# A change to a kernel

A Trainium2 kernel in Tile. Each change is traced through the code before it is run; then its result is given, and at the end why.

## The inputs

From the reference program:

~~~python
D_MODEL = 1024
BATCH = 1
SEQ = 128
DEPTH = 1
DEC_BATCH = 1
DEC_SEQ = 512
PAST_LEN = 128
GRID_W = 64
D_HYENA = 1024
N_HEADS = 16
HEAD_DIM = 64
D_ATTN = N_HEADS * HEAD_DIM
WIN_ROWS_MAX = 8
WIN_COLS = 16
FILTER_EMB = 33
FILTER_BANDS = (FILTER_EMB - 1) // 2
FILTER_HIDDEN = 64
DECAY_TARGET = 1e-2
FAST_DECAY_PCT = 0.3
SLOW_DECAY_PCT = 1.5
MIN_DECAY = math.log(DECAY_TARGET) / SLOW_DECAY_PCT
MAX_DECAY = math.log(DECAY_TARGET) / FAST_DECAY_PCT
DECAY_SHIFT = 0.05
LN_EPS = 1e-5
ALPHA = (2.0 * DEPTH) ** 0.25
BETA = (8.0 * DEPTH) ** -0.25
D_IN = 4 * D_HYENA + 4 * D_ATTN + 2 * D_MODEL
NEG_INF = -1e30
kernel_name = "hyena_natten_gated_deepnorm_step"
_drawn_inputs = setup_inputs
def setup_inputs(seed: int = 0) -> dict:
    key = jax.random.key(seed)
    ks = jax.random.split(key, 24)
    def nrm(k, shape, s):
        return jax.random.normal(k, shape, jnp.float32) * s
    return {
        "x_prompt": nrm(ks[0], (BATCH, SEQ, D_MODEL), 1.0),
        "x_sample": nrm(ks[1], (DEC_BATCH, DEC_SEQ, D_MODEL), 1.0),
        "c": nrm(ks[2], (DEC_BATCH, D_MODEL), 1.0),
        "cache_k": nrm(ks[3], (DEC_BATCH, DEPTH, PAST_LEN, N_HEADS, HEAD_DIM), 1.0),
        "cache_v": nrm(ks[4], (DEC_BATCH, DEPTH, PAST_LEN, N_HEADS, HEAD_DIM), 1.0),
        "c_ctx": nrm(ks[5], (D_MODEL,), 1.0),
        "w_ada": nrm(ks[6], (DEPTH, D_MODEL, 3 * D_MODEL), 0.5 * D_MODEL ** -0.5),
        "b_ada": nrm(ks[7], (DEPTH, 3 * D_MODEL), 0.02),
        "w_in": nrm(ks[8], (DEPTH, D_MODEL, D_IN), D_MODEL ** -0.5),
        "conv_w": nrm(ks[9], (DEPTH, 3, 3 * D_HYENA), 0.5),
        "conv_b": nrm(ks[10], (DEPTH, 3 * D_HYENA), 0.02),
        "filt_w1": nrm(ks[11], (DEPTH, FILTER_EMB, FILTER_HIDDEN), FILTER_EMB ** -0.5),
        "filt_b1": nrm(ks[12], (DEPTH, FILTER_HIDDEN), 0.1),
        "filt_w2": nrm(ks[13], (DEPTH, FILTER_HIDDEN, FILTER_HIDDEN), FILTER_HIDDEN ** -0.5),
        "filt_b2": nrm(ks[14], (DEPTH, FILTER_HIDDEN), 0.1),
        "filt_w3": nrm(ks[15], (DEPTH, FILTER_HIDDEN, 2 * D_HYENA), 0.1 * FILTER_HIDDEN ** -0.5),
        "filt_freq": 1.0 + nrm(ks[16], (DEPTH, 2, FILTER_HIDDEN), 0.1),
        "hyena_d": nrm(ks[17], (DEPTH, D_HYENA), 0.5),
        "rpb": nrm(ks[18], (DEPTH, N_HEADS, 2 * WIN_ROWS_MAX - 1, 2 * WIN_COLS - 1), 0.1),
        "w_bh": nrm(ks[19], (DEPTH, D_HYENA, D_MODEL), BETA * D_HYENA ** -0.5),
        "w_ba": nrm(ks[20], (DEPTH, D_ATTN, D_MODEL), BETA * D_ATTN ** -0.5),
        "w_out": nrm(ks[21], (DEPTH, D_MODEL, D_MODEL), BETA * D_MODEL ** -0.5),
        "ln_g": 1.0 + nrm(ks[22], (DEPTH, D_MODEL), 0.01),
        "ln_b": nrm(ks[23], (DEPTH, D_MODEL), 0.01),
    }
def setup_inputs(seed=0):
    import zlib
    import numpy as np
    out = dict(_drawn_inputs(seed))
    spreads = {}
    factors = {'c': 2.863,
     'cache_k': 8.0,
     'cache_v': 8.0,
     'conv_w': 3.017,
     'conv_b': 8.0,
     'filt_w1': 4.364,
     'filt_b1': 8.0,
     'filt_w2': 4.569,
     'filt_b2': 8.0,
     'filt_w3': 4.2,
     'filt_freq': 8.0,
     'hyena_d': 4.01,
     'rpb': 8.0,
     'w_bh': 3.058,
     'w_ba': 4.928,
     'w_out': 2.879,
     'ln_g': 5.65,
     'ln_b': 5.817}
    for name, (base, spread) in spreads.items():
        noise = np.random.default_rng([zlib.crc32(name.encode()), seed]).standard_normal(out[name].shape)
        drawn = base * np.exp(spread * noise) if base else spread * noise
        out[name] = __import__('jax').numpy.asarray(drawn.astype(out[name].dtype))
    for name, factor in factors.items():
        out[name] = (out[name] * factor).astype(out[name].dtype)
    return out
~~~

## The kernel

This version passes the check below. Parts that the changes do not touch are left out, as marked.

~~~python
import math
from contextlib import ExitStack
import numpy as np
import concourse.bass as bass
import concourse.tile as tile
from concourse import mybir
from concourse._compat import with_exitstack
F32 = mybir.dt.float32
F32R = mybir.dt.float32r
AF = mybir.ActivationFunctionType
ALU = mybir.AluOpType
PSUM = bass.MemoryType.PSUM
D = 1024
LP = 128
LS = 512
NK = 8
NT = 640
HALF = 320
PC = 0
# ... lines 20 to 28 left out
T_Q, T_K, T_V, T_GA, T_MH, T_MA, T_BH, T_BA, T_WO = 32, 40, 48, 56, 64, 72, 80, 88, 96
# ... lines 30 to 38 left out
def tile_hyena_natten_step(ctx: ExitStack, tc: tile.TileContext, a, o):
    nc = tc.nc
    P = 128
# ... lines 42 to 49 left out
    def load_to(dst, src):
        ins = nc.sync.dma_start(dst, src)
# ... lines 52 to 57 left out
    def weave(main, side, n_main, n_side, late=0):
        done, taken = 0, 0
        for _ in main:
            done += 1
            while taken * n_main < (done - late) * n_side:
                if next(side, StopIteration) is StopIteration:
                    break
                taken += 1
        for _ in side:
            pass
# ... lines 68 to 74 left out
    const = left.enter_context(tc.tile_pool(name="const", bufs=1))
    wp = left.enter_context(tc.tile_pool(name="wp", bufs=2))
# ... lines 77 to 86 left out
    def split(dst_h, dst_l, src, eng=None):
        hi = nc.scalar.activation(dst_h, src, AF.Copy)
        return hi, (eng or nc.vector).tensor_tensor(dst_l, src, f(dst_h), op=ALU.subtract)
    def row(pool, tag, name, dt=F32, bufs=NK + 1):
# ... lines 91 to 93 left out
    yh_d, ya_d, mh_d, ma_d = (dram.tile([NK, P, NT], F32, tag=t, name=t) for t in ("yh_d", "ya_d", "mh_d", "ma_d"))
    def load_pack(i):
        pack = const.tile([P, sum(n for _, n in PACKS[i])], F32, tag=f"pack{i}", name=f"pack{i}")
# ... lines 97 to 104 left out
    bss = const.tile([P, 2, NK], F32, tag="bss", name="bss")
    hH = hp.tile([P, NK, NT], F32R, tag="hH", name="hH")
    hL = hp.tile([P, NK, NT], F32R, tag="hL", name="hL")
    st = const.tile([P, NK, 32], F32, tag="st", name="st")
    early, raws, banks = {}, {}, {}
    def wraw(i):
        raws[i] = wp.tile([P, 1024], F32, tag="raw", bufs=3, name=f"raw{i}")
        load_to(raws[i][:], a["wall"][i])
    def wtile(i, eng=None, dst=None, width=P):
# ... lines 114 to 118 left out
            wh = wp.tile([P, 1024], F32R, tag="wh", name=f"wh{i}")
            wl = wp.tile([P, 1024], F32R, tag="wl", bufs=3, name=f"wl{i}")
            dst = [wh[:]], [wl[:]]
        raw, n = raws.pop(i), 1024 // len(dst[0])
        if eng == "dma":
            (wh,), (wl,) = dst
            nc.scalar.activation(wl, raw[:], AF.Copy, scale=-1.0)
            nc.gpsimd.dma_start(wl, a["wall"][i], accum_op=ALU.add)
            nc.scalar.activation(wh, raw[:], AF.Copy)
        else:
            for j, (wh, wl) in enumerate(zip(*dst)):
                split(wh, wl, raw[j] if type(raw) is list else raw[:, n * j : n * j + n], eng)
# ... lines 131 to 135 left out
    def bank(i, ps_pair=None):
        return ps_pair or [acc(f"mm{i}_{hf}") for hf in range(2)]
    def accumulate(ps, w, k, xh, xl, lead=(0, 1, 2)):
        passes = (w[0], xh), (w[0], xl), (w[1], xh)
        for i in lead:
            wt, x = passes[i]
            for hf in range(2):
                nc.tensor.matmul(
                    ps[hf][:, :HALF], wt[k], x[:, hf * HALF : (hf + 1) * HALF],
                    start=(i == 0 and k == 0), stop=(i == lead[2] and k == NK - 1), skip_group_check=True,
                )
    def proj(i, xh=None, xl=None, eng=None, dst=None, low_last=False):
        if i in banks:
            return banks.pop(i)
        w = wtile(i, eng, dst)
        ps = bank(i)
        if low_last:
            steps = [(i, k) for k in range(NK) for i in range(2)] + [(2, k) for k in range(NK)]
            for n, (i, k) in enumerate(steps):
                for p, cs in zip(ps, CS):
                    nc.tensor.matmul(
                        p[:, :HALF], w[i // 2][k], (hH, hL)[i % 2][:, k, cs],
                        start=n == 0, stop=n == len(steps) - 1, skip_group_check=True,
                    )
                if n % 3 == 2 and n < len(steps) - 1:
                    yield
            return ps
        for k in range(NK):
            accumulate(ps, w, k, xh[k] if xh else hH[:, k], xl[k] if xl else hL[:, k])
            if k < NK - 1:
                yield
        return ps
# ... lines 168 to 173 left out
    def temp(tag, name, bufs=1):
# ... lines 175 to 180 left out
    def sin_layer(fs, products, dst):
# ... lines 182 to 187 left out
        for i, p in enumerate(ps):
# ... lines 189 to 201 left out
    def hidden_layers():
        z, w1, w2 = out["zemb"], out["fw1"][:33], out["fw2"]
        hf1 = temp("u", "hf1", 4)[:, :320]
        yield from sin_layer(out["fs1"], [(0, 64 * i, w1, z[:, 320 * i : 320 * i + 320]) for i in range(2)], hf1)
        hf2 = blocks[:, 2 * NT : 3 * NT]
        rows_ = [slice(64 * i, 64 * i + 64) for i in range(2)]
        yield from sin_layer(out["fs2"], [(i, 0, w2[rs], hf1[rs]) for i, rs in enumerate(rows_)], hf2)
        nc.scalar.activation(hid[:], hf2, AF.Copy)
# ... lines 210 to 220 left out
    def prologue():
# ... lines 222 to 244 left out
        th0 = const.tile([P, 2 * NK], F32, tag="th0", name="th0")
        spare = const.tile([P, 1], F32, tag="spare", name="spare")
# ... lines 247 to 251 left out
        nc.vector.tensor_copy(bss[:, 0], out["bss"][:, :NK])
        nc.vector.tensor_scalar_add(bss[:, 1], out["bss"][:, NK:], 1.0)
# ... lines 254 to 256 left out
        for k in range(NK):
            xw = wp.tile([P, 1024], F32, tag="raw", bufs=3, name=f"xw{k}")
# ... lines 259 to 268 left out
            nc.scalar.activation(row_[:], psa[:, : 2 * P], AF.Copy)
# ... lines 270 to 277 left out
            else:
                nc.scalar.activation(wh, wf, AF.Copy)
# ... lines 280 to 295 left out
            mod = const.tile([P, 2, 2], F32, tag="mod", bufs=4, name=f"mod{k}")
# ... lines 297 to 308 left out
            if k == 7:
                raw = raws.pop(9)
                nc.scalar.activation(w9[:, 0], raw[:], AF.Copy)
# ... lines 312 to 324 left out
    def dft_high(*parts):
        for i in parts:
            cs = slice(i * 640, i * 640 + 640)
            nc.scalar.activation(flat(dftH)[:, cs], out["dft"][:, cs], AF.Copy)
    def dft_consts():
        raw = out["dft"]
# ... lines 331 to 338 left out
        raw = hwa.tile([P, 1280], F32, tag="dinv", name="dinv")
# ... lines 340 to 345 left out
    def dft_pair(ps, cls, c_src, s_src):
        for i, (sh, sl) in enumerate((c_src, s_src)):
# ... lines 348 to 357 left out
    def filter_spectrum(q):
# ... lines 359 to 370 left out
        for i, op in enumerate((ALU.add, ALU.subtract)):
# ... lines 372 to 403 left out
        nc.scalar.activation(x[:, 0:6:5], two(pa[:]), AF.Copy)
# ... lines 405 to 422 left out
        nc.scalar.activation(t[:], two(pc[:]), AF.Copy)
# ... lines 424 to 435 left out
        def turn(dst, v, i, src):
            nc.vector.scalar_tensor_tensor(x[:, dst], v, sgn[:, i : i + 1], x[:, src], op0=ALU.mult, op1=ALU.add)
# ... lines 438 to 449 left out
        opened_by[1:] = [nc.scalar.activation(x[:, 4:10:5], two(pp[:]), AF.Copy)]
# ... lines 451 to 463 left out
    def gapped_product(y, x):
        nc.vector.tensor_tensor(y[:, :LP], y[:, :LP], x[:, :LP], op=ALU.mult)
        xs, yb = by_row(x[:, GAP:NG]), y[:, SC : SC + LS]
        for b0, n, src in ((0, 1, xs[:, :, 7:8]), (1, 7, xs[:, :, 0:7])):
            ys = from_blocks(yb[:, 64 * b0 : 64 * (b0 + n)], n)
            nc.vector.tensor_tensor(ys, ys, src, op=ALU.mult)
    def conv_tile(i, dst):
        lo, hi = yield from proj(i, eng="dma")
# ... lines 472 to 474 left out
        nc.scalar.activation(zs[:, 1 : 1 + LP], lo[:, :LP], AF.Copy)
        nat = by_row(zs[:, GAP + 1 : NG + 1])
        nc.scalar.activation(nat[:, :, 7:8], from_blocks(lo[:, B7], 1), AF.Copy)
        nc.scalar.activation(nat[:, :, 0:2], from_blocks(lo[:, B01], 2), AF.Copy)
        nc.scalar.activation(nat[:, :, 2:7], from_blocks(hi[:, :HALF], 5), AF.Copy)
# ... lines 480 to 483 left out
    CS = (slice(0, HALF), slice(HALF, NT))
    def gate(th, p):
        nc.vector.scalar_tensor_tensor(th, th, 1.0, p[:, :HALF], op0=ALU.add, op1=ALU.mult)
    def gate_tile(i, dst, eng=None, low_last=False):
        ps = yield from proj(i, eng=eng, low_last=low_last)
        for p, cs in zip(ps, CS):
            nc.scalar.activation(dst[:, cs], p[:, :HALF], AF.Tanh, scale=0.5)
            gate(dst[:, cs], p)
    def quarter_head(q):
        us = []
        out[f"u{q}"] = us
        for i in range(2):
# ... lines 496 to 501 left out
            yield from conv_tile(*tiles[0])
            yield
            yield from conv_tile(*tiles[1])
# ... lines 505 to 508 left out
    def quarter_tail(q):
        yh = out["yh"]
        for i in range(2):
            n = 2 * q + i
            x0 = hwa.tile([P, ROW], F32, tag="cv", bufs=2, name=f"x0_{n}")
            yield from conv_tile(16 + n, x0)
            yield
            yh[n] = row(yhp, "yh", f"yh{n}")
            yield from gate_tile(24 + n, yh[n][:], "dma")
            gapped_product(yh[n], x0)
            opened.add(n)
            yield
    def long_conv(q):
# ... lines 522 to 524 left out
        def src(cls):
# ... lines 526 to 536 left out
        for g in range(2):
            srcs = [src(2 * g), src(2 * g + 1)]
# ... lines 539 to 543 left out
            if g == 0:
                nc.scalar.activation(e[:, 0:2], two(pc[:]), AF.Copy)
                nc.scalar.activation(e[:, 2:4], two(psn[:]), AF.Copy)
# ... lines 547 to 552 left out
        s4 = src(4)
        pp = aux(f"p_X{q}")
        dft_pair((pp[:, 0:256], pp[:, 256:512]), 4, *s4)
        nc.scalar.activation(X[:, 4:10:5], two(pp[:]), AF.Copy)
# ... lines 557 to 572 left out
    def long_conv_back(q):
# ... lines 574 to 588 left out
        for g, rs_ in enumerate(((0, 2), (1, 3), (4,))):
            pb = aux(f"yb{q}_{g}")
            dst = ye[:, 2 * g : 2 * g + 2] if g < 2 else yp
            for i, r in enumerate(rs_):
# ... lines 593 to 601 left out
            nc.scalar.activation(dst, two(pb[:]) if g < 2 else pb[:, :256], AF.Copy)
            yield
    def gated_conv(q):
# ... lines 605 to 611 left out
        for i in range(2):
# ... lines 613 to 617 left out
            for j, r in enumerate((0, 2, 1, 3)):
                nc.tensor.transpose(oy[:, r * P : r * P + P], ye[:, j, i * P : i * P + P], ident)
            yp_ = yh[:, PC : PC + LP]
            nc.vector.tensor_tensor(yp_, yp_, outp[:, i * P : i * P + P], op=ALU.mult)
            ys = yh[:, SC : SC + LS].rearrange("p (b r d c) -> p r b d c", b=8, r=8, d=2)
            yo = oy[:].rearrange("p (c r b d) -> p r b d c", c=4, r=8, b=8)
            nc.vector.tensor_tensor(ys[:, :, 0], ys[:, :, 0], yo[:, :, 7], op=ALU.mult)
            for d in range(2):
                v = ys[:, :, 1:, d]
                nc.vector.tensor_tensor(v, v, yo[:, :, :7, d], op=ALU.mult)
            nc.sync.dma_start(yh_d[n], yh[:])
            yield
    N_CONV, N_BACK, N_GATED = 10, 7, 2
    def braid(x, y):
        gens = [x, y]
        while gens:
            for g in list(gens):
                if next(g, StopIteration) is StopIteration:
                    gens.remove(g)
                else:
                    yield
    def chain(*gens):
        for g in gens:
            yield from g
    SUMS = ("t1", "t3", "t2", "t4")
    tok = {t: [{}, {}] for t in SUMS}
    def part(t, r, i, j):
        return f(t[:, 4 * i + 2 * r : 4 * i + 2 * r + 2, CS[j]])
    def step(dst, r, i, j, op):
        for t in (hH, hL):
            nc.vector.tensor_tensor(dst, dst, part(t, r, i, j), op=op)
    def scratch(early, name):
        t = hw.tile([P, ROW], F32, tag="u", bufs=4, name=name) if early else at.tile([P, 1024], F32, tag="tm", bufs=4, name=name)
        return two(t[:, :NT])
    def keep(name, r, t):
        pools = [(yhp, "yh", NK + 1)] * 8 if r == 0 else [(tp, "tr", 4)] * 4 + [(sp, "tr", 3)] * 3 + [(at, "tr", 1)]
        for i in range(2):
# ... lines 655 to 660 stand in the diff
        tc.keep_in_program_order(nc.vector.tensor_tensor(t, hi, lo, op=ALU.add))
        return t
    def first_sums(r, out_):
        t2, t1 = (scratch(True, f"ts{r}{i}") for i in range(2))
        tc.keep_in_program_order(nc.vector.tensor_tensor(t1, part(hH, r, 0, 1), part(hL, r, 0, 1), op=ALU.add))
        yield
        nc.vector.tensor_tensor(t2, t1, part(hH, r, 0, 0), op=ALU.subtract)
        nc.vector.tensor_tensor(t2, t2, part(hL, r, 0, 0), op=ALU.subtract)
        yield
        keep("t1", r, t2)
        yield
        nc.vector.tensor_tensor(t1, part(hH, r, 1, 1), t1, op=ALU.subtract)
        nc.vector.tensor_tensor(t1, t1, part(hL, r, 1, 1), op=ALU.add)
        yield
        keep("t3", r, t1)
        out_.append(t2)
        yield
    def second_sum(r, t):
        step(t, r, 1, 1, ALU.subtract)
        yield
        keep("t2", r, t)
        yield
    def third_sum(r, t):
        step(t, r, 1, 0, ALU.add)
# ... lines 685 to 700 stand in the diff
            if i >= first and i % every == 0:
                next(side, None)
            yield
        for _ in side:
            pass
    at = sp = tp = None
    with tc.manual_schedule(engines={mybir.EngineType.PE, mybir.EngineType.DVE, mybir.EngineType.Activation}):
        prologue()
        opening = list(last)
        head = quarter_head(0)
        next(head)
        dft_high(0, 1)
    tc.keep_in_program_order(opening[0])
    dft_consts()
    weave(head, filter_spectrum(0), 2 + NK, N_FILTER)
    pinned[0] = False
    for q in range(3):
        weave(chain(quarter_head(q + 1), quarter_tail(q)), chain(gated_conv(q - 1) if q else (), long_conv(q), braid(long_conv_back(q), filter_spectrum(q + 1))),
              8 * NK, N_GATED * min(q, 1) + N_CONV + N_BACK + N_FILTER)
    ident = out["ident"]
    def rows(h):
        return slice(64 * h, 64 * h + 64)
    def blk(b, n):
        return slice(LP + 64 * b, LP + 64 * (b + n))
    PS_ = slice(PC, PC + LP)
    SLOT = dict(q=NT, ql=NT, k=896, kl=896, v=5 * 256)
    def slot(j, tag, name, dt=F32):
        pool = out["slots_l" if j % 2 == 0 else "slots_q" if tag[0] == "q" else "slots_r"]
        return pool.tile([P, SLOT[tag]], dt, tag=tag, name=name)
    def whole(t):
        return t
    def heads_of(t):
        return two(t)[:, :, :P]
    def q_half(j, hf, src):
        if f"q{j}" not in out:
            out[f"q{j}"], out[f"ql{j}"] = [slot(j, t, f"{t}{j}", F32R) for t in ("q", "ql")]
        q, ql = out[f"q{j}"], out[f"ql{j}"]
        parts = (
            ((slice(256, 576), slice(0, HALF)),) if hf else
            ((slice(0, 128), slice(0, 128)), (slice(128, 256), slice(192, 320)), (slice(576, NT), B7))
        )
        def scale(cs):
            return -0.125 if cs.start == 0 else 0.125
        for cs, ss in parts:
# ... lines 745 to 758 stand in the diff
        parts = (
            ((slice(128, 192), whole, src[:, :64]), (slice(320, 832), heads_of, two(src[:, 64:HALF]))) if hf else
            ((slice(704, 768), whole, src[:, B7]), (slice(0, 128), whole, src[:, B01]), (KP, whole, src[:, PS_]))
        )
# ... lines 763 to 773 stand in the diff
            raw = out[f"ck{j}"]
# ... lines 775 to 785 stand in the diff
        if m:
            v = [slot(0, t, f"v{m}{t}")[:, :n] for t, n in (("k", 512), ("kl", 768))]
            v = [v[0], v[1][:, :512], v[1][:, 512:]]
        else:
            out["v0"] = slot(0, "v", "v0")
            v = [out["v0"][:, 512 * i : min(512 * i + 512, 1280)] for i in range(3)]
        def passes(k):
            wh, wl = w[k // 4][0][k % 4], w[k // 4][1][k % 4]
            return ((hH, wh, k == 0, False), (hL, wh, False, False), (hH, wl, False, k == NK - 1))
        for half in range(2):
            ks = range(4 * half, 4 * half + 4)
            for k in ks:
                for x, wk, first, last in passes(k):
                    for t in range(4):
                        nc.tensor.matmul(
                            ps[t // 2][:, t % 2 * 256 : t % 2 * 256 + 256], x[:, k, P * t : P * t + P], wk,
                            start=first and t % 2 == 0, stop=last, skip_group_check=True,
                        )
                yield
            if half:
                for i in range(2):
                    nc.scalar.activation(v[i], ps[i][:], AF.Copy)
            else:
                pe = acc(f"ve{m}")
            for k in ks:
                for x, wk, first, last in passes(k):
                    nc.tensor.matmul(pe[:, :256], x[:, k, P * 4 :], wk, start=first, stop=last, skip_group_check=True)
            yield
        nc.scalar.activation(v[2], pe[:, :256], AF.Copy)
        nc.sync.dma_start(o["new_v"][:, m * 256 : m * 256 + 256], v[0][:, :256])
        for i in range(3 if m else 0):
            nc.sync.dma_start(v_d[m][:, 512 * i : min(512 * i + 512, 1280)], v[i])
        yield
    def values_back(m):
        out[f"v{m}"] = slot(m, "v", f"v{m}")
        load_to(out[f"v{m}"][:], v_d[m])
# ... lines 822 to 833 stand in the diff
    def attention_setup():
        nonlocal at, sp
        while "early_sums" not in out:
            yield
        hy.close()
        sp = ac.enter_context(tc.tile_pool(name="sp", bufs=1, side="right"))
        at = ac.enter_context(tc.tile_pool(name="at", bufs=1, side="right"))
        biases[0] = [bias_tile(h) for h in range(2)]
        for b, c in ((0, 0), (3, 320)):
            for h in range(2):
                edges[b, h] = at.tile([P, 384], F32, tag=f"edge{b}{h}", name=f"edge{b}{h}")
                nc.gpsimd.memset(edges[b, h][:, c : c + 64], 0.0)
        yield
    def bias_tile(hd):
        tm = at.tile([P, 1024], F32, tag="tm", bufs=4, name=f"tm{hd}")
        load_to(tm[:], a["bias"][hd])
        return tm
    def score(dst, j, qs, ks):
        q, ql, k, kl = (out[f"{t}{j}"] for t in ("q", "ql", "k", "kl"))
        for i, (x, y) in enumerate(((q, k), (ql, k), (q, kl))):
            for h in range(2):
                nc.tensor.matmul(dst[h], x[rows(h), qs], y[rows(h), ks], start=i == 0, stop=i == 2, skip_group_check=True)
    def scores(j, b, s):
        lo, hi = KWIN[b]
        score([t[:, : hi - lo] for t in s], j, blk(2 * b, 2), slice(lo, hi))
    LIVE = (slice(64, 384), slice(0, 384), slice(0, 384), slice(0, 320))
    def probs(j, b, s, tm):
        lo, hi = TWIN[b]
        res = []
        for h in range(2):
            p = edges[b, h] if b in (0, 3) else at.tile([P, 384], F32, tag="p", bufs=4, name=f"p{j}_{h}_{b}")
            pv = p[:, LIVE[b]]
            sm = at.tile([P, 3], F32, tag="sm", bufs=8, name=f"sm{j}_{h}_{b}")
            ins = nc.vector.tensor_tensor_reduce(
                pv, s[h][:, : hi - lo], tm[h][:, lo:hi], -1.0, 3.0e38, ALU.add, ALU.min, accum_out=sm[:, 0:1]
            )
# ... lines 870 to 882 left out
    def transposed(j, b, ps):
        res = []
        for h in range(2):
# ... lines 886 to 888 left out
            for i, x in enumerate(parts):
                nc.tensor.transpose(pt[:, i * P : i * P + P], x, ident)
            ptS = at.tile([P, 384 if b % 2 else 512], F32, tag=f"pts{b % 2}", bufs=2, name=f"pts{j}_{h}_{b}")
            nc.scalar.activation(ptS[:, :n], pt[:, :n], AF.Copy)
# ... lines 893 to 900 left out
            cv = at.tile([P, P], F32, tag="cacheV", bufs=2, name=f"cv{j}")
# ... lines 902 to 905 left out
    def block_probs(n, s):
# ... lines 907 to 921 left out
        if b == 1 and j + 1 < NK:
# ... lines 923 to 934 left out
    def block_values(n, o_):
        j, b = divmod(n, 4)
        for i, (t, _) in enumerate(CHUNKS[b]):
# ... lines 938 to 941 left out
    def prompt_values(j, o_):
        for h in range(2):
            pvm(o_[rows(h)], val(j, 0, h), head[j]["t", 2][h][:, 384:], True, True)
        gated(j, o_, PS_)
    def tiled(i):
        ns = [n for n in (2 * i, 2 * i + 1) if n < 4 * NK]
# ... lines 948 to 967 left out
    def attend(j):
        for i in range(2 * j, 2 * j + 2 if j < 7 else 2 * j + 4):
            tiled(i)
            yield
            if 0 < i < 17:
                turned(i)
                yield
    N_ATT = 4
    def operand(name):
        if name in tok:
            return lambda i, k: tok[name][i][k // 2][:, HALF * (k % 2) : HALF * (k % 2) + HALF]
# ... lines 979 to 983 left out
    def prepare(i0, i1, pin):
        for i in (i0, i1):
            if i not in raws:
                wraw(i)
                loads[i] = last[0]
        ra, rb = raws.pop(i0), raws.pop(i1)
        a11, a12, a21, a22 = (r[:, 512 * h : 512 * h + 512] for r in (ra, rb) for h in range(2))
        src = {0: a11, 4: a12, 5: a22}
        wb = {}
        s_cols = 512 if i0 >= T_BH else NT
        def wsum(j, x, y, op, dst=None):
            src[j] = dst if dst is not None else sp.tile([P, s_cols], F32, tag="s", bufs=3 if i0 >= T_BH else 2, name=f"s{j}_{i0}")[:, :512]
            ins = nc.vector.tensor_tensor(src[j], x, y, op=op)
            if pin and j == 2:
                tc.keep_in_program_order(ins)
        def prep(j):
            if j > 6:
                return
            wb[j] = wp.tile([P, 2, 512], F32R, tag=RING[j % 5], bufs=2 if RING[j % 5] == "wh" else 3, name=f"wb{i0}_{j}")
            if i0 > T_BA and j in (4,):
                nc.scalar.activation(wb[j][:, 1], src[j], AF.Copy, scale=-1.0)
                nc.gpsimd.dma_start(wb[j][:, 1], a["wall"][i0 + (j == 5)][:, 512 * (j > 0) : 512 * (j > 0) + 512], accum_op=ALU.add)
                high[i0, j] = nc.scalar.activation(wb[j][:, 0], src[j], AF.Copy)
            else:
                high[i0, j] = split(wb[j][:, 0], wb[j][:, 1], src[j])[0]
        wsum(2, a11, a21, ALU.subtract)
        wsum(1, src[2], a22, ALU.subtract)
        for j in range(3):
            prep(j)
        wsum(3, a21, a22, ALU.add)
        wsum(6, a12, src[1], ALU.add, src[1])
        for j in range(3, 5):
            prep(j)
        ready[i0] = wb, prep
    def pair_tile(i0, i1, use, operand=operand):
        def halfrow(tag, bufs, name):
            return sp.tile([P, HALF if i0 >= T_BH else 384], F32, tag=tag, bufs=bufs, name=f"{name}{i0}")[:, :HALF]
        if i0 not in ready:
            prepare(i0, i1, False)
        wb, prep = ready.pop(i0)
        ps = {}
        for j in range(7):
            if j < 4:
                ps["xyvz"[j]] = acc(f"sp{i0}_{j}")[:, :HALF]
            dst, x = ps["xyvzxvz"[j]], operand(ORDER[j])
            for k in range(4):
                wh, wl = (wb[j][:, i, P * k : P * k + P] for i in range(2))
                for i, (wk, xi) in enumerate(((wh, 0), (wh, 1), (wl, 0))):
                    nc.tensor.matmul(
                        dst, wk, x(xi, k), start=j < 4 and k == 0 and i == 0, stop=k == 3 and i == 2, skip_group_check=True,
                    )
                if k == 1:
                    yield
            if j == 0:
                u = halfrow("u", 1, "u")
                nc.scalar.activation(u, dst, AF.Copy)
            elif j == 1:
                nc.vector.tensor_tensor(u, dst, u, op=ALU.add)
            elif j == 4:
                use(0, 0, dst)
            else:
                if j != 3:
                    c = halfrow("c", 4, f"c{j}_")
                after = nc.vector.tensor_tensor(c, dst, c if j == 3 else u, op=ALU.add)
                if j != 2:
                    use(*{3: (1, 1), 5: (1, 0), 6: (0, 1)}[j], c)
            prep(j + 5)
            if j == 3 and i0 in GATED_AT:
                gate_row(after)
                gate_load()
            if j == (3 if i0 < T_BH else 1) and (i0, i1) in follow:
                prepare(*follow[i0, i1], True)
# ... lines 1056 to 1062 stand in the diff
                for n in (j, j + 1):
                    out[f"sg{n}"] = at.tile([P, NT], F32, tag="sg", bufs=2, name=f"sg{n}")
            sg = out[f"sg{j + i}"][:, CS[hf]]
            nc.scalar.activation(sg, src, AF.Tanh, scale=0.5)
            gate(sg, src)
        yield from pair_tile(T_GA + j, T_GA + j + 1, use)
    def mix(m):
        t0, dst = (T_MH, mh_d) if m < 4 else (T_MA, ma_d)
        n0 = 2 * (m % 4)
        def use(i, hf, src):
            th = sp.tile([P, 384], F32, tag="c", bufs=4, name=f"th{m}")[:, :HALF] if hf == i == 0 else src
            nc.scalar.activation(th, src, AF.Tanh, scale=0.5)
            nc.scalar.dma_start(dst[n0 + i][:, CS[hf]], th)
        yield from pair_tile(t0 + n0, t0 + n0 + 1, use)
    N_PAIR = 14
    def qk_(j):
        return T_Q + j, T_K + j
    def ga_(j):
        return T_GA + j, T_GA + j + 1
    def mix_(m):
        t = (T_MH if m < 4 else T_MA) + 2 * (m % 4)
# ... lines 1084 to 1097 stand in the diff
    def gate_load():
        k = gate_n[0] // 2
        if gate_n[0] % 2 == 0 and k < NK:
            gate_raw[k] = gp.tile([P, D], F32, tag="gr", name=f"gate{k}")[:]
            load_to(gate_raw[k], a["wgate"][k])
    def gate_row(after):
        k, c = divmod(gate_n[0], 2)
        s_ = st[:, k, c : c + 1]
        if k == 0:
            ins = nc.vector.tensor_scalar_mul(gbc[:, c], gate_raw[k], s_)
        else:
            ins = nc.vector.scalar_tensor_tensor(gbc[:, c], gate_raw[k], s_, gbc[:, c], op0=ALU.mult, op1=ALU.add)
        behind(ins, after)
        tc.keep_in_program_order(ins)
        gate_n[0] += 1
    rs = left.enter_context(ExitStack())
    out["slots_r"] = rs.enter_context(tc.tile_pool(name="slots_r", bufs=1))
    def yh_home(i):
        if i < 4:
            return slot(0, ("q", "ql", "k", "kl")[i], f"yhs{i}", F32R)[:, :NT]
        return row(yhp, "yh", f"yhs{i}", F32R)[:] if i < 13 else row(tp, "tr", f"yhs{i}", F32R, 4)[:]
    yhH, yhL, yraw = [], [], {}
    def yh_raw(n):
        if n not in (4, 5):
            if n % 2 == 0:
                out["stage"] = slot(0, "v", f"yhraw{n}")
            yraw[n] = out["stage"][:, NT * (n % 2) : NT * (n % 2) + NT]
        else:
            yraw[n] = slot(1, ("k", "kl")[n % 2], f"yhraw{n}")[:, :NT]
        load_to(yraw[n], yh_d[n])
        if n == 2:
            behind(last[0], loads[mix_(6)[1]])
    def yh_split(n):
        yhH.append(yh_home(2 * n))
        yhL.append(yh_home(2 * n + 1))
        hi, _ = split(yhH[n], yhL[n], yraw[n])
        if n < 2:
            behind(hi, high[T_GA + 6, 6])
        elif n == 2:
            behind(hi, high[mix_(6)[0], 4])
    def last_pair(main):
        for i, _ in enumerate(main):
            if i == 0:
                for n in range(2):
                    yh_raw(n)
                    yh_split(n)
            elif i == 5:
                wraw(T_BH)
                yh_raw(2)
                yh_raw(3)
                wraw(T_BH + 1)
# ... lines 1149 to 1155 stand in the diff
            4: ((queries_keys(5), mix(3), gates_a(4)), 3 * N_PAIR),
            5: ((queries_keys(6), mix(4)), 2 * N_PAIR),
            6: ((queries_keys(7), mix(5), gates_a(6)), 3 * N_PAIR),
            7: ((mix(6), last_pair(mix(7))), 2 * N_PAIR),
        }[j]
    with tc.manual_schedule(engines={mybir.EngineType.PE}):
        values_back(1)
        before = last[0]
        gate_load()
        behind(last[0], before)
        for j in range(8):
# ... lines 1167 to 1173 stand in the diff
        yh_raw(n)
    for n in range(2, NK):
        yh_split(n)
        if n in (3, 4):
            yh_raw(n + 3)
    rs.close()
    mp = tail.enter_context(tc.tile_pool(name="mp", bufs=1, side="right"))
    sp = tail.enter_context(tc.tile_pool(name="sp2", bufs=1, side="right"))
    lp = left.enter_context(tc.tile_pool(name="lp", bufs=1))
    yaHs, yaLs = (hp.tile([P, NK, NT], F32R, tag=t, name=f"ya_{t}") for t in ("hH", "hL"))
    yaH, yaL = ([t[:, n] for n in range(NK)] for t in (yaHs, yaLs))
    wo = {}
    nc.gpsimd.memset(eps[:], LN_EPS)
    ts = {t: [lp.tile([P, 4, HALF], F32R, tag=f"{t}{i}", name=f"ya_{t}{i}") for i in range(2)] for t in ("t4", "t2", "t3", "t1")}
    wo_raw = {}
    OUT_RAW = {1: 0, 2: 2, 3: 4}
    def out_load(k):
        if k in OUT_RAW:
            wo_raw[k] = mp.tile([P, 2 * NT], F32, tag=f"mh{OUT_RAW[k]}", name=f"wo{k}")[:, :D]
        else:
            wo_raw[k] = wp.tile([P, D], F32, tag="raw", bufs=3, name=f"wo{k}")[:]
        load_to(wo_raw[k], a["wall"][T_WO + k])
    def out_weight(k):
        if k not in wo_raw:
            out_load(k)
        if 0 < k < 5:
            wh, wl = (lp.tile([P, 4 * HALF], F32R, tag=f"{('t2', 't3', 't1', 't4')[k - 1]}{i}", name=f"wo{k}_{i}")[:, :D] for i in range(2))
        elif k == 0:
            wh = slot(0, "v", f"woh{k}", F32R)[:, :D]
            wl = gp.tile([P, D], F32R, tag="gr", name=f"wol{k}")[:]
        else:
            if k == 5:
                wh = hp.tile([P, NK * NT], F32R, tag="hH", name="woh5")[:, :D]
                wl = wp.tile([P, D], F32R, tag="raw", bufs=3, name="wol5")[:]
            else:
                wh = wp.tile([P, D], F32R, tag="wh", name=f"woh{k}")[:]
                wl = wp.tile([P, D], F32R, tag="wl", bufs=3, name=f"wol{k}")[:]
        wo[k] = wh, wl
        split(wh, wl, wo_raw[k])
    def turned_sums(k):
# ... lines 1214 to 1219 left out
        ):
            d = prev[t] = sp.tile([P, HALF], F32, tag="c", bufs=4, name=f"y{t}_{k}")[:]
# ... lines 1222 to 1239 left out
    def gate_bias():
        quarter = lp.tile([P, 1], F32R, tag="quarter", name="quarter")
        nc.scalar.activation(quarter[:], eps[:], AF.Copy, scale=0.0, bias=0.25)
        b0 = gp.tile([P, D], F32, tag="gr", name="b0")
        load_to(b0[:], a["rows"][0:1].to_broadcast([P, D]))
        for c in range(2):
            for half in range(2):
# ... lines 1247 to 1251 left out
                for i, g in enumerate((gh, gl)):
                    nc.tensor.matmul(pg[:], quarter[:].to_broadcast([P, P]), g, start=i == 0, stop=i == 1)
                nc.vector.scalar_tensor_tensor(gbc[:, c, cs], b0[:, cs], 0.25, pg[:], op0=ALU.mult, op1=ALU.add)
    firsts = [proj(T_BH + n, yhH, yhL) for n in range(2)]
    with tc.manual_schedule(engines={mybir.EngineType.PE}):
# ... lines 1257 to 1260 left out
        for n in range(NK):
            ps = firsts[n] if n < 2 else now(proj(T_BH + n, yhH, yhL))
# ... lines 1263 to 1268 left out
            if n < NK - 2:
# ... lines 1270 to 1283 left out
        def merged(n, hf, src):
            th = mas[n][:, CS[hf]]
            gate(th, src)
            pending.append((n, hf, th))
        def finish():
            if not pending:
                return
            n, hf, th = pending.pop(0)
            nc.vector.tensor_tensor(th, th, mh(n)[:, CS[hf]], op=ALU.add)
            split(mH[n][:, CS[hf]], mL[n][:, CS[hf]], th)
# ... lines 1294 to 1302 left out
        for p, (i0, i1) in enumerate(pairs):
            if p == 0:
                wraw(T_BA + 2)
                raw_early(T_BA + 3, gp.tile([P, D], F32, tag="gr", name="raw91"))
# ... lines 1307 to 1309 left out
            for i, _ in enumerate(pair_tile(i0, i1, lambda i, hf, src: merged(2 * p + i, hf, src), ya_operand)):
# ... lines 1311 to 1315 left out
                    raw_early(T_BA + 7, gp.tile([P, D], F32, tag="gr", name="raw95"))
# ... lines 1317 to 1327 left out
    def out_tile(t, split_cols):
        c0 = PC if t == 0 else SC + (t - 1) * P
        if split_cols:
            po = [aux(f"out{t}_{i}") for i in range(len(split_cols))]
            parts = [[(po[i][:, : n], c, n)] for i, (c, n) in enumerate(split_cols)]
        else:
            parts = [[(acc(f"out{t}_{hf}")[:], hf * 512, 512) for hf in range(2)]]
# ... lines 1335 to 1346 left out
    def norm_tile(t, ps, last):
# ... lines 1348 to 1351 left out
        for i, (src, c, n) in enumerate(ps):
            h = slice(c, c + n)
            nc.vector.tensor_tensor(r[:, h], g[:, h], src, op=ALU.mult)
# ... lines 1355 to 1361 left out
        for c, n, eng in ((0, 512, nc.sync), (512, 256, nc.sync), (768, 256, nc.scalar)) if last else ((0, D, nc.sync),):
            h = slice(c, c + n)
            nc.vector.scalar_tensor_tensor(r[:, h], r[:, h], mv[:, 2:3], bc[:, 1, h], op0=ALU.mult, op1=ALU.add)
            eng.dma_start(o["y"][t, :, h], r[:, h])
    for i in range(2):
        load_to(bc[:, i], a["rows"][i + 1 : i + 2].to_broadcast([P, D]))
    res = hp.tile([P, NK, NT], F32, tag="hL", name="res")[:].rearrange("p k n -> p (k n)")
# ... lines 1369 to 1374 left out
def _host_constants():
# ... lines 1376 to 1396 left out
    for cls in range(5):
# ... lines 1398 to 1401 left out
        for i, fn in enumerate((np.cos, np.sin)):
# ... lines 1403 to 1469 left out
def _packed(arrays):
    for i, parts in enumerate(PACKS):
# ... lines 1472 to 1478 left out
_OUTS = dict(y=(5, 128, 1024), new_kT=(8, 128, 128), new_v=(128, 1024))
def kernel(**inputs):
    import concourse.bacc as _bacc
    from concourse.bass_utils import run_bass_kernel_spmd as _run
# ... lines 1483 to 1490 left out
    new_k = np.ascontiguousarray(r["new_kT"].reshape(1024, 128).T).reshape(1, 1, 128, 16, 64)
# ... lines 1492 to 1495 left out
~~~

## The check

Each version is built for the chip and then run in the instruction-level simulator with its race detector on. The run must end, and the outputs must be finite and agree with the reference within bounds. A version can fail by a data race, a semaphore race, a deadlock, NaN or inf, wrong values, a read of memory that it has not written, or a refusal by the build. The simulator fills memory that was never written with NaN and refuses most reads of bytes that still belong to an earlier tile. Tile gives a tile its slot at its first write; tiles of one tag take their slots in the order in which the code first writes them, while other ready work may be reordered; a deadlock over slots is found when the kernel is built.

## Change 1, to the kernel above

~~~diff
--- before.py
+++ after.py
@@ -655,6 +655,9 @@
             pool, tag, bufs = pools[2 * SUMS.index(name) + i]
             tok[name][i][r] = row(pool, tag, f"{name}_{r}{i}", F32R, bufs)
         split(two(tok[name][0][r][:]), two(tok[name][1][r][:]), t)
+    def first_pair():
+        prepare(*runs[0][0], False)
+        yield
     def again(name, r):
         t = scratch(False, f"again_{name}{r}")
         hi, lo = (f(two(tok[name][i][r][:])) for i in range(2))
@@ -685,16 +688,18 @@
         yield
         keep("t4", r, t)
         yield
-    def early_sums():
+    def row0_sums():
         t = []
         yield from first_sums(0, t)
         yield from second_sum(0, t[0])
-        yield from first_sums(1, t)
+    def row1_sums():
+        yield from first_sums(1, [])
         out["early_sums"] = True
     def late_sums():
         t = again("t1", 1)
         yield from second_sum(1, t)
         yield from third_sum(1, t)
+        yield from first_pair()
         yield from third_sum(0, again("t2", 0))
     def alongside(main, side, every, first=0):
         for i, _ in enumerate(main):
@@ -745,14 +750,10 @@
             nc.scalar.activation(q[:, cs], src[:, ss], AF.Copy, scale=scale(cs))
         for cs, ss in parts:
             nc.vector.scalar_tensor_tensor(ql[:, cs], src[:, ss], scale(cs), f(q[:, cs]), op0=ALU.mult, op1=ALU.subtract)
-    def queries(j):
-        for hf, p in enumerate((yield from proj(T_Q + j, eng="dma", low_last=True))):
-            q_half(j, hf, p[:, :HALF])
-        yield
     def cached_keys(j):
         raw = out[f"ck{j}"] = const.tile([P, 196], F32, tag="pack1", name=f"ck{j}")[:, :P]
         load_to(raw, a["ck"][j])
-    def k_half(j, hf, src, psum=True):
+    def k_half(j, hf, src):
         if f"k{j}" not in out:
             out[f"k{j}"], out[f"kl{j}"] = [slot(j, t, f"{t}{j}", F32R) for t in ("k", "kl")]
         k, kl = out[f"k{j}"], out[f"kl{j}"]
@@ -763,11 +764,7 @@
         for cs, shape, x in parts:
             nc.scalar.activation(shape(k[:, cs]), x, AF.Copy)
         if not hf:
-            kp = src[:, PS_]
-            if psum:
-                kp = const.tile([P, P], F32, tag="kp", name=f"kp{j}")[:]
-                nc.scalar.activation(kp, src[:, PS_], AF.Copy)
-            nc.sync.dma_start(o["new_kT"][j], kp)
+            nc.sync.dma_start(o["new_kT"][j], src[:, PS_])
         for cs, shape, x in parts:
             nc.vector.tensor_tensor(shape(kl[:, cs]), x, f(shape(k[:, cs])), op=ALU.subtract)
         if not hf:
@@ -775,11 +772,6 @@
             nc.scalar.activation(heads_of(k[:, 192:704]), raw.unsqueeze(1).to_broadcast([P, 2, P]), AF.Copy)
             for cs in (slice(192, 320), slice(448, 576)):
                 nc.vector.tensor_tensor(kl[:, cs], raw, f(k[:, cs]), op=ALU.subtract)
-    def keys(j):
-        cached_keys(j)
-        for hf, p in enumerate((yield from proj(T_K + j, eng="dma", low_last=True))):
-            k_half(j, hf, p[:, :HALF])
-        yield
     def values(m):
         w = [wtile(T_V + 2 * m + i, "dma", width=256) for i in range(2)]
         ps = [acc(f"v{m}_{i}") for i in range(2)]
@@ -822,12 +814,12 @@
     N_VALUES = 11
     def hand_over():
         nonlocal tp
-        yield from quarter_tail(3)
+        yield from alongside(quarter_tail(3), row0_sums(), 3, 8)
         hwa_stack.close()
         out["slots_l"] = left.enter_context(tc.tile_pool(name="slots_l", bufs=1))
         out["slots_q"] = left.enter_context(tc.tile_pool(name="slots_q", bufs=1))
         tp = left.enter_context(tc.tile_pool(name="tp", bufs=1))
-        yield from alongside(chain(values(1), values(2), values(3), queries(0), keys(0), values(0)), early_sums(), 1)
+        yield from alongside(chain(values(1), values(2), values(3), values(0)), row1_sums(), 1)
     tail = ctx.enter_context(ExitStack())
     ac = ctx.enter_context(ExitStack())
     edges, biases = {}, {}
@@ -1056,7 +1048,7 @@
             yield
     def queries_keys(j):
         cached_keys(j)
-        yield from pair_tile(T_Q + j, T_K + j, lambda i, hf, src: k_half(j, hf, src, False) if i else q_half(j, hf, src))
+        yield from pair_tile(T_Q + j, T_K + j, lambda i, hf, src: k_half(j, hf, src) if i else q_half(j, hf, src))
     def gates_a(j):
         def use(i, hf, src):
             if (i, hf) == (1, 1):
@@ -1084,14 +1076,14 @@
         return t, t + 1
     runs = (
         (
-            qk_(1), ga_(0), qk_(2), mix_(0), qk_(3), mix_(1), ga_(2), qk_(4), mix_(2), qk_(5), mix_(3), ga_(4),
+            qk_(0), qk_(1), ga_(0), qk_(2), mix_(0), qk_(3), mix_(1), ga_(2), qk_(4), mix_(2), qk_(5), mix_(3), ga_(4),
             qk_(6), mix_(4), qk_(7), mix_(5), ga_(6), mix_(6), mix_(7),
         ),
     )
     follow = {x: y for run in runs for x, y in zip(run, run[1:])}
-    GATED_AT = [runs[0][i][0] for i in (0, 1, 2, 3, 5, 6, 7, 8, 10, 11, 12, 13, 15, 16, 17, 18)]
+    GATED_AT = [runs[0][i + 1][0] for i in (0, 1, 2, 3, 5, 6, 7, 8, 10, 11, 12, 13, 15, 16, 17, 18)]
     weave(hand_over(), chain(gated_conv(2), long_conv(3), long_conv_back(3), gated_conv(3), attention_setup(), late_sums()),
-          4 * NK + 3 * N_VALUES + 16, 2 * N_GATED + N_CONV + N_BACK + 7)
+          65, 2 * N_GATED + N_CONV + N_BACK + 7)
     gp = left.enter_context(tc.tile_pool(name="gp", bufs=1))
     gbc = gp.tile([P, 2, D], F32, tag="gbc", name="gbc")
     gate_raw, gate_n = {}, [0]
@@ -1149,7 +1141,7 @@
             yield
     def mains(j):
         return {
-            0: ((queries_keys(1), gates_a(0)), 2 * N_PAIR),
+            0: ((queries_keys(0), queries_keys(1), gates_a(0)), 2 * N_PAIR),
             1: ((queries_keys(2), mix(0)), 2 * N_PAIR),
             2: ((queries_keys(3), mix(1), gates_a(2)), 3 * N_PAIR),
             3: ((queries_keys(4), mix(2)), 2 * N_PAIR),
@@ -1167,7 +1159,7 @@
             main, n_main = mains(j)
             if j in (3, 5):
                 values_back(j // 2 + 1)
-            weave(chain(*main), attend(j), n_main, N_ATT if j < 7 else N_ATT + 3, 1 if j in (2, 4, 6) else 0)
+            weave(chain(*main), attend(j), n_main, N_ATT if j < 7 else N_ATT + 3, 18 if j == 0 else int(j in (2, 4, 6)))
     ac.close()
     pinned[0] = True
     for n in range(4, 6):
~~~

### Trace

1. The diff, hunk by hunk.
- `first_pair()` is new: it calls `prepare(*runs[0][0], False)`, touching tags `raw`, `wh`, `wl` and `s`.
- `early_sums` splits into `row0_sums` and `row1_sums`. `late_sums` gains `first_pair()` before `third_sum(0, ...)`.
- `queries`, `keys` and the `kp` copy go. `k_half` sends `src[:, PS_]` to DRAM directly.
- `hand_over` runs `row0_sums` beside `quarter_tail(3)`. Its chain becomes values 1, 2, 3, 0 with `row1_sums`.
- `runs` gains `qk_(0)` in front, and `GATED_AT` shifts by one.
- The weave constant goes from 81 to 65.
- `mains(0)` gains `queries_keys(0)`, and weave j = 0 gets `late=18`.

2. Does the DMA in `k_half` now read PSUM? The Trainium skill's PSUM page says DMA cannot reach PSUM. `k_half` is now called only with `i` = 1. `pair_tile` passes PSUM only in `use(0, 0, dst)`; the (1,1) and (1,0) calls pass `c`, from `halfrow`, which is SBUF. The source is legal.

3. Does `GATED_AT` still name the same pairs? `runs[0][i + 1]` with one element added in front gives the old elements, 16 of them. `follow` now has qk_(0) → qk_(1), so qk_(1) is prepared inside the first pair. Consistent.

4. Row-0 sums and the `yh` ring of 9. `quarter_tail(3)` yields at least 7+1+7+1 = 16 times per i, so 32 in all. `alongside(..., 3, 8)` advances the sums at i = 9, 12, 15, ..., 30.
- `keep("t1")` falls at 15, `keep("t3")` at 21 and `keep("t2")` at 27. yh6 comes after index 7 and yh7 after index 23.
- With t2 there are six sum tiles plus yh6 and yh7, which is 8. yh4 and yh5 are consumed by `gated_conv(2)`, the first two side steps, traced by main step 5. The ring has room.

5. Scratch tag `u`, 4 slots: two u3 tiles, then `ts00` and `ts01` at main step 10. Whether u2 has a reader later than `gated_conv(2)` is in lines left out; `gated_conv(2)` itself is traced before that point. `ts1x` comes after the row-0 scratch is finished. Nothing printed breaks here.

6. Does `attention_setup` still terminate? `row1_sums` sets `out["early_sums"]` on its sixth `next`, about main step 38. `attention_setup` is reached at side step 21, later. `hy.close()` then follows all the `scratch(True)` uses.

7. Are the names read by `prepare` ready? `sp` is opened in `attention_setup`, before `late_sums` in the chain. `prepare` and `runs` are defined before the weave runs. `loads`, `high`, `ready` and `RING` are not defined in the printed stretch after the weave, so their definitions lie in the omitted lines ahead of it.

8. When is `prepare(32, 40)` traced, relative to `values(0)`?
- Side: `gated_conv(2)` 2, `long_conv(3)` 9, `long_conv_back(3)` 7 and `gated_conv(3)` 2 make 20. `attention_setup` is step 21. `second_sum(1)` takes 22 and 23, `third_sum(1)` takes 24 and 25, and `first_pair` is step 26.
- Weave calls side step 26 when 25 · 65 = 1625 < 28 · done, so at done = 59.
- Main: the tail takes 32. Each `values` yields 4+1+4+1+1 = 11, as `N_VALUES` says. `values(1)` is 33–43, `values(2)` 44–54, `values(3)` 55–65 and `values(0)` 66–76.
So `prepare` is traced in the middle of `values(3)`, and `values(0)` calls `wtile` seven steps later. More yields in the tail would only widen that gap.

9. What does `prepare` hold? It runs `prep(0)` to `prep(4)`, each writing `wb[j]` with `tag=RING[j % 5]`, bufs 2 for `wh` and else 3. The contents of `RING` are left out. The recycling `prep(j + 5)` after product j fits a five-tile ring, two `wh` and three `wl`, which are exactly the slots of those tags. The last readers of these tiles are the matmuls of `pair_tile(32, 40)`, reached through `queries_keys(0)` in `mains(0)`, after the whole weave.

10. What does `values(0)` need? `w = [wtile(T_V + 2 * m + i, "dma", width=256) ...]` takes two `wh` and two `wl` tiles on the printed default path. Could they be served from `early`? The start of `wtile` is left out; no printed line fills `early` for tiles 48 and 49. The `wh` tiles are first written after the `wb` tiles and so need a slot that `wb` holds.

11. Can the pair matmuls run first and release it? Under `manual_schedule` PE keeps the written order, and these matmuls come after those of `values(0)`. Even apart from that, `pair_tile` writes `acc(f"sp{i0}_{j}")`, an accumulator taken after `v0_0`, `v0_1` and `ve0` from the same helper. If these share a tag, they must first be written in that order. `v0_0` is written by a matmul that reads the `values(0)` weight. The chain is: weight write of `values(0)` waits for release of `wb`, that for the pair's matmuls, those for the `values(0)` matmuls, and those for the weight write. That is a cycle.

12. Would `values(3)` be hurt too? Its weights are taken at main step 55, before `prepare`, so they drain normally and let `wb[0..4]` in. In the old code `pair_tile` called `prepare` itself, after every `values` weight had been taken. The move is what closes the cycle.

13. Raw ring: `rb` stays live for `src[5]` = a22 until `prep(5)`, leaving two of three slots for `values(0)`. That tag alone does not block.

14. Weighing: the DMA source, the row-0 ring and the gate indices close on printed lines. The fault met first is the slot cycle over `wh`/`wl` between the early-prepared pair and `values(0)`. It follows from the counts 59 against 66 and does not depend on timing. The remaining doubt is the omitted `RING`, the head of `wtile` and the side yields in left-out lines, where three or more extra would shift `first_pair` to 66 or later. The forecast is a deadlock over slots, found at build.

Verdict before the run: it deadlocks (chance of passing: 17 in 100).

### Result

The version deadlocked.

~~~text
DeadlockException: Deadlock detected!
Tile gate1_5020 (needed by I-5021, InstDMACopy from kernel.py::51) is waiting for a slot of tag 'gr' of pool 'gp' (bufs=1); all of that tag's slots are held by gate0_4511.
Tile cv2_5609 (needed by I-5610, InstDMACopy from kernel.py::51) is waiting for a slot of tag 'cacheV' of pool 'at' (bufs=2); all of that tag's slots are held by cv0_4719, cv1_5107.
Tile wl48_4361 (needed by I-4362, InstActivation from kernel.py::125) is waiting for a slot of tag 'wl' of pool 'wp' (bufs=3); all of that tag's slots are held by wb32_1_4268, wb32_2_4271, wb32_4_4280.
Tile wh48_4360 (needed by I-4364, InstActivation from kernel.py::127) is waiting for a slot of tag 'wh' of pool 'wp' (bufs=2); all of that tag's slots are held by wb32_0_4265, wb32_3_4277.
Tile raw33_4585 (needed by I-4586, InstDMACopy from kernel.py::51) is waiting for a slot of tag 'raw' of pool 'wp' (bufs=3); all of that tag's slots are held by raw40_4259, raw48_4358, raw49_4365.
Tile v3_7340 (needed by I-7341, InstDMACopy from kernel.py::51) is waiting for a slot of tag 'v' of pool 'slots_r' (bufs=1); all of that tag's slots are held by v1_4509.
Tile tm4_5176 (needed by I-5177, InstDMACopy from kernel.py::51) is waiting for a slot of tag 'tm' of pool 'at' (bufs=4); all of that tag's slots are held by tm0_4072, tm1_4074, tm2_4770, tm3_4772.
Tile ck3_5585 (needed by I-5586, InstDMACopy from kernel.py::51) is waiting for a slot of tag 'pack1' of pool 'const' (bufs=1); all of that tag's slots are held by ck2_5094.
If the tiles on a line above must be live at the same time, raise bufs= for their tag or give some of them another tag.
  line 1479, in kernel: with tile.TileContext(nc, schedule_with_timeline_sim=True) as tc:
~~~

## Trying a fix

Steps 8 to 11 found this: `wl48` and `wh48` of `values(0)` wait behind `wb32_0` to `wb32_4`, whose readers follow its matmuls. `prepare` must come after both `wtile` calls; the end of `hand_over`'s chain fixes that order without counts, with `sp` already open.

~~~diff
--- before.py
+++ after.py
@@ -700,5 +700,4 @@
         yield from second_sum(1, t)
         yield from third_sum(1, t)
-        yield from first_pair()
         yield from third_sum(0, again("t2", 0))
     def alongside(main, side, every, first=0):
@@ -820,5 +819,5 @@
         out["slots_q"] = left.enter_context(tc.tile_pool(name="slots_q", bufs=1))
         tp = left.enter_context(tc.tile_pool(name="tp", bufs=1))
-        yield from alongside(chain(values(1), values(2), values(3), values(0)), row1_sums(), 1)
+        yield from alongside(chain(values(1), values(2), values(3), values(0), first_pair()), row1_sums(), 1)
     tail = ctx.enter_context(ExitStack())
     ac = ctx.enter_context(ExitStack())
~~~

All weights of `values(0)` now take `wh` and `wl` before the pair, and their matmuls release them without it. `sp` opens at side step 21, well before main step 77, and the side list returns to 27 steps. `third_sum(0)` is now traced before the pair's sums, which share no tile with it. A second fault in the first weave of pair 32, its `pack1` or `k` slots, could have been hidden, but the later pairs use the same pattern. Chance of passing: 84 in 100.

The patched version passed the check.

The run confirms that placing `first_pair()` behind `values(0)` ends the slot cycle and that no second fault stood behind it in the check; the patched version was not run on a chip. The patch cures the fault. It gives up the place of the preparation ahead of `third_sum(0)`. "without counts" holds for the weight order alone: that `sp` is open rests on the weave's pacing and on left-out yields.

## Why change 1 failed

The deciding rule comes from the check's statement: tiles of one tag are first written in code order, so when all slots of its tag are held a later tile waits until an earlier holder's readers are done, and those readers must not depend on the later tile. Before the change, `if i0 not in ready` placed the first preparation inside `pair_tile`, after every `values` weight.

On a chip. The build stops while the instructions are being ordered, so no program exists and nothing reaches a chip.

The trace in hindsight. Steps 8 to 11 decided it; their counts, 11 yields per `values` and 59 against 66, hold on recounting. Step 11's first reason, "Under `manual_schedule` PE keeps the written order", is unsupported for this pair of streams: the weave holding `values(0)` stands outside the printed `manual_schedule` blocks. Its second reason, the shared `acc` order, rests on a helper left out.

The message settles three doubts left open: `RING` does give two `wh` and three `wl` tiles, `values(0)` does take the default path of `wtile`, and unseen yields did not push `prepare` past it. It also bears out step 13: raw40 holds one slot and raw48 and raw49 the other two. The patched version passed with the preparation moved behind `values(0)` and every other part of the change kept, which bears out the order as the fault.

To carry over. When weight preparation is hoisted into a woven side generator, compute the main step at which it is traced and check that no later-written tile that needs a slot held by the hoisted tiles must be used before the readers that would free that slot.
